# A change to a kernel

A Trainium2 kernel in Tile for eight cores. Each change is traced through the code before it is run; then its result is given, and at the end why.

## The inputs

From the reference program:

~~~python
D_MODEL = 1024
BATCH = 1
SEQ = 512
DEPTH = 2
N_A_LAYERS = DEPTH // 2
N_B_LAYERS = DEPTH - N_A_LAYERS
HEAD_DIM = 64
MIX_WIDTH = D_MODEL
MEM_HEADS = 4
MEM_WIDTH = MEM_HEADS * HEAD_DIM
MAIN_WIDTH = MIX_WIDTH - MEM_WIDTH
CHUNK = 128
A_GROUPS = 6
A_GROUP_DIM = MAIN_WIDTH // A_GROUPS
FOX_HEADS = MAIN_WIDTH // HEAD_DIM
Q_BLOCK = 128
N_MEM = 256
D_FF = -(-8 * D_MODEL // (3 * 256)) * 256
RMS_EPS = 1e-6
LN_EPS = 1e-5
FORGET_BIAS = 4.0
kernel_name = "yoco_gmlp_fox_memory_hybrid"
_drawn_inputs = setup_float32
def setup_float32(seed: int = 0) -> dict:
    key = jax.random.key(0)
    ks = jax.random.split(key, 24)
    f32 = jnp.float32
    def dense(k, shape, fan_in):
        return jax.random.normal(k, shape, f32) * (fan_in ** -0.5)
    def gain(k, shape):
        return 1.0 + 0.05 * jax.random.normal(k, shape, f32)
    x = jax.random.normal(ks[0], (BATCH, SEQ, D_MODEL), f32)
    mem = jax.random.normal(ks[1], (BATCH, N_MEM, D_MODEL), f32)
    w_shared_kv = jnp.concatenate([
        dense(ks[19], (D_MODEL, 2 * MAIN_WIDTH), D_MODEL),
        0.1 * dense(ks[20], (D_MODEL, FOX_HEADS), D_MODEL)], axis=-1)
    return {
        'x': x,
        'mem': mem,
        'ln_mix_pre': gain(ks[2], (DEPTH, D_MODEL)),
        'ln_mix_post': gain(ks[3], (DEPTH, D_MODEL)),
        'ln_ffn_pre': gain(ks[4], (DEPTH, D_MODEL)),
        'ln_ffn_post': gain(ks[5], (DEPTH, D_MODEL)),
        'ln_mem': gain(ks[6], (DEPTH, D_MODEL)),
        'w_mem_kv': dense(ks[7], (DEPTH, D_MODEL, 2 * MEM_WIDTH), D_MODEL),
        'w_out': dense(ks[8], (DEPTH, MIX_WIDTH, D_MODEL), MIX_WIDTH),
        'w_ffn_gate': dense(ks[9], (DEPTH, D_MODEL, D_FF), D_MODEL),
        'w_ffn_up': dense(ks[10], (DEPTH, D_MODEL, D_FF), D_MODEL),
        'w_ffn_down': dense(ks[11], (DEPTH, D_FF, D_MODEL), D_FF),
        'w_in_a': dense(ks[12], (N_A_LAYERS, D_MODEL, 2 * MAIN_WIDTH + MEM_WIDTH), D_MODEL),
        'w_spatial': dense(ks[13], (N_A_LAYERS, A_GROUPS, CHUNK, CHUNK), CHUNK),
        'b_spatial': 1.0 + 0.05 * jax.random.normal(ks[14], (N_A_LAYERS, A_GROUPS, CHUNK), f32),
        'ln_v_g': gain(ks[15], (N_A_LAYERS, MAIN_WIDTH)),
        'ln_v_b': 0.02 * jax.random.normal(ks[16], (N_A_LAYERS, MAIN_WIDTH), f32),
        'ln_shared': gain(ks[17], (D_MODEL,)),
        'w_shared_kv': w_shared_kv,
        'b_forget': FORGET_BIAS + 0.1 * jax.random.normal(ks[18], (FOX_HEADS,), f32),
        'w_in_b': dense(ks[21], (N_B_LAYERS, D_MODEL, MAIN_WIDTH + MEM_WIDTH), D_MODEL),
    }
def setup_float32(seed=0):
    import zlib
    import numpy as np
    out = dict(_drawn_inputs(seed))
    spreads = {}
    factors = {'ln_mem': 5.18,
     'ln_v_b': 5.969,
     'b_forget': 28.472,
     'b_spatial': 2.788,
     'ln_v_g': 4.021,
     'ln_shared': 8.0}
    for name, (base, spread) in spreads.items():
        noise = np.random.default_rng([zlib.crc32(name.encode()), seed]).standard_normal(out[name].shape)
        drawn = base * np.exp(spread * noise) if base else spread * noise
        out[name] = jnp.asarray(drawn.astype(out[name].dtype))
    for name, factor in factors.items():
        out[name] = (out[name] * factor).astype(out[name].dtype)
    return out
def setup_inputs():
    return {k: jnp.asarray(v).astype(jnp.bfloat16) for k, v in setup_float32(0).items()}
~~~

## The kernel

This version passes the check below. Parts that the changes do not touch are left out, as marked.

~~~python
import functools
import numpy as np
import concourse.bass as bass
from concourse import mybir
from concourse.libnrt import PhysicalAddress, get_dma_mask_from_physical, logical_to_physical_core_id
BF = mybir.dt.bfloat16
F32 = mybir.dt.float32
A = mybir.AluOpType
AF = mybir.ActivationFunctionType
AX = mybir.AxisListType
NODE = 128
NEG = -1.0e30
def input_shard_spec():
    q = ("core_b", "hbm")
    return {
        "w_ffn_gate": (None, None, q),
        "w_ffn_up": (None, None, q),
        "w_ffn_down": (None, q, None),
    }
@functools.cache
def phys_table(node4):
    return [logical_to_physical_core_id(lg, node4, trn_type="TRN2") for lg in range(NODE)]
@functools.cache
def reach(a, b):
    return get_dma_mask_from_physical(a, b)
def bf16(a):
    import ml_dtypes
    return np.asarray(a, dtype=np.float32).astype(ml_dtypes.bfloat16)
# ... lines 29 to 44 left out
def kernel(tc, ins, outs):
# ... lines 46 to 48 left out
    cdram = nc.inline_tensor(consts_np, name="kconsts")
    mdram = nc.inline_tensor(masks_np, name="kmasks")
# ... lines 51 to 59 left out
    ):
        def wt(shape, dt, name):
            return W.tile(shape, dt, name=name)
        def st(shape, dt, name):
            n = int(np.prod(shape[1:])) * (4 if dt == F32 else 2)
            for size, bufs in ((512, 4), (768, 6), (1024, 7), (1536, 5), (2048, 3)):
                if size // 2 < n <= size and n >= 300:
                    big = S.tile([128, size // 4], F32, name=name, tag="c%d" % size, bufs=bufs)
                    v = big[0:shape[0], 0:(n + 3) // 4]
                    if dt != F32:
                        v = v.bitcast(dt)
                    if len(shape) == 3:
                        v = v.rearrange("p (a b) -> p a b", a=shape[1])
                    return v
            return S.tile(shape, dt, name=name, tag=name)
        def pa(shape, dt, name):
            return PA.tile(shape, dt, name=name, tag="a")
        xt = [wt([128, 1024], BF, f"x{i}") for i in range(2)]
        xo = [wt([32, 1024], BF, f"xo{i}") for i in range(2)]
        cons = wt([128, 640], BF, "cons")
        ident = cons[:, 0:128]
        triu = cons[:, 128:256]
        mask = wt([128, 768], BF, "mask")
        wv0 = wt([128, 8, 256], BF, "wv0")
        wuq = wt([128, 8, 256], BF, "wuq")
        mem = wt([128, 2, 1024], BF, "mem")
        wmk = [wt([128, 8, 128], BF, f"wmk{l}") for l in range(2)]
        wsp = wt([128, 3, 128], BF, "wsp")
        brow = wt([1, 3, 128], BF, "brow")
        gstk = wt([88, 128], BF, "gstk")
        lnv = wt([128, 2, 192], BF, "lnv")
        wo = [wt([128, 2, 1024], BF, f"wo{l}") for l in range(2)]
        wgu = [wt([128, 8, 1408], BF, f"wgu{l}") for l in range(2)]
        wd = [wt([128, 6, 1024], BF, f"wd{l}") for l in range(2)]
        wkf = wt([128, 8, 195], BF, "wkf")
        wv1 = wv0
        wq1 = wuq
        bfg = wt([67, 1], BF, "bfg")
        kp = lambda ap: ap.rearrange("(k p) c -> p k c", p=128)
        sp = nc.sync
        rowx = [g * 128, (3 - g) * 128]
        X = ins["x"][0]
        act = nc.scalar
        gains = [("ln_mix_pre", 0), ("ln_mem", 1), ("ln_mix_post", 2), ("ln_ffn_pre", 3), ("ln_ffn_post", 4)]
        def load_gain(eng, n, i):
            eng.dma_start(out=gstk[16 * i:16 * i + 16, :], in_=ins[n].rearrange("l (k p) -> (l k) p", p=128))
        act.dma_start(out=cons[:, 0:256], in_=cdram[:, 0:256])
        load_gain(act, *gains[0])
        load_gain(act, *gains[1])
        sp.dma_start(out=xt[0][:], in_=X[bass.ds(rowx[0], 128), :])
        sp.dma_start(out=wv0[:], in_=kp(ins["w_in_a"][0, :, bass.ds(768 + t * 192, 256)]))
        sp.dma_start(out=wuq[:], in_=kp(ins["w_in_a"][0, :, bass.ds(t * 192, 256)]))
        sp.dma_start(out=xt[1][:], in_=X[bass.ds(rowx[1], 128), :])
        sp.dma_start(out=mem[:], in_=ins["mem"][0].rearrange("(m p) d -> p m d", p=128))
        sp.dma_start(out=lnv[:, 0, :], in_=ins["ln_v_g"][0:1, bass.ds(t * 192, 192)].to_broadcast([128, 192]))
        sp.dma_start(out=lnv[:, 1, :], in_=ins["ln_v_b"][0:1, bass.ds(t * 192, 192)].to_broadcast([128, 192]))
        for j in range(3):
            gi = (t * 3 + j) // 2
            sp.dma_start(out=wsp[:, j, :], in_=ins["w_spatial"][0, bass.ds(gi, 1)].rearrange("a t s -> t (a s)"))
            sp.dma_start(out=brow[0:1, j, :], in_=ins["b_spatial"][0, bass.ds(gi, 1), :])
        def load_wmk(l):
            for v in range(2):
                sp.dma_start(out=wmk[l][:, :, 64 * v:64 * v + 64],
                             in_=kp(ins["w_mem_kv"][l, :, bass.ds(256 * v + t * 64, 64)]))
        load_wmk(0)
        sp.dma_start(out=wuq[:, :, 192:256], in_=kp(ins["w_in_a"][0, :, bass.ds(1536 + t * 64, 64)]))
        for i in range(2):
            sp.dma_start(out=xo[i][:], in_=X[bass.ds(rowx[i] + t * 32, 32), :])
        for n, i in gains[2:]:
            load_gain(sp, n, i)
        sp.dma_start(out=gstk[80:88, :], in_=ins["ln_shared"].rearrange("(k p) -> k p", p=128))
        def load_wo(l):
            w = ins["w_out"][l]
            sp.dma_start(out=wo[l][:, 0, :], in_=w[bass.ds(t * 192, 128), :])
            sp.dma_start(out=wo[l][0:64, 1, :], in_=w[bass.ds(t * 192 + 128, 64), :])
            sp.dma_start(out=wo[l][64:128, 1, :], in_=w[bass.ds(768 + t * 64, 64), :])
        def load_ffn(l):
            wg = ins["w_ffn_gate"][l].rearrange("(k p) c -> p k c", p=128)
            wu = ins["w_ffn_up"][l].rearrange("(k p) c -> p k c", p=128)
            parts = 1 + l
            for k in range(8):
                for q in range(parts):
                    n = 704 // parts
                    sp.dma_start(out=wgu[l][:, k, n * q:n * q + n], in_=wg[:, k, n * q:n * q + n])
            sp.dma_start(out=wgu[l][:, :, 704:768], in_=wu[:, :, 640:704])
            for k in range(8):
                for q in range(parts):
                    n = 640 // parts
                    sp.dma_start(out=wgu[l][:, k, 768 + n * q:768 + n * q + n], in_=wu[:, k, n * q:n * q + n])
            for k in range(6):
                for q in range(parts):
                    n = 1024 // parts
                    r = 128 if k < 5 else 64
                    sp.dma_start(out=wd[l][0:r, k, n * q:n * q + n],
                                 in_=ins["w_ffn_down"][l, 128 * k:128 * k + r, n * q:n * q + n])
        load_wo(0)
        load_ffn(0)
        skv = ins["w_shared_kv"]
        sp.dma_start(out=wkf[:, :, 0:192], in_=kp(skv[:, bass.ds(t * 192, 192)]))
        sp.dma_start(out=wkf[:, :, 192:195], in_=kp(skv[:, bass.ds(1536 + t * 3, 3)]))
        sp.dma_start(out=bfg[64:67, :], in_=ins["b_forget"][bass.ds(t * 3, 3)].unsqueeze(1))
        sp.dma_start(out=cons[:, 256:640], in_=cdram[:, 256:640])
        sp.dma_start(out=mask[:], in_=mdram[bass.ds(g, 1)].rearrange("a p c -> p (a c)"))
        load_wo(1)
        load_wmk(1)
        load_ffn(1)
        nc.scalar.preload_act_table_set("gelu_apprx_tanh_and_others")
        mhalf = wt([128, 32], F32, "mhalf")
        nc.vector.memset(mhalf[:], -0.5)
        ones = wt([128, 128], BF, "ones")
        nc.vector.memset(ones[:], 1.0)
        onesf = wt([128, 128], F32, "onesf")
# ... lines 172 to 176 left out
        gT = wt([128, 88], F32, "gT")
        gps0 = pa([128, 32], BF, "gps0")
        nc.tensor.transpose(gps0[:], gstk[0:32, :], ident[0:32, 0:32])
        nc.vector.tensor_copy(gT[:, 0:32], gps0[:])
        def prep_gains():
            gps = pa([128, 88], BF, "gps")
            nc.tensor.transpose(gps[:], gstk[:], ident[0:88, 0:88])
            nc.vector.tensor_copy(gT[:, 32:88], gps[:, 32:88])
        GI = {"mix_pre": 0, "mem": 1, "mix_post": 2, "ffn_pre": 3, "ffn_post": 4}
        def gain(n, l):
            i = GI[n]
            return gT[:, 16 * i + 8 * l:16 * i + 8 * l + 8]
        wsT = wt([128, 3, 128], BF, "wsT")
        def prep_spatial():
            wps = pa([128, 3, 128], BF, "wps")
            for j in range(3):
                nc.tensor.transpose(wps[:, j, :], wsp[:, j, :], ident)
            nc.vector.tensor_tensor(wsT[:], wps[:], triu.unsqueeze(1).to_broadcast([128, 3, 128]), op=A.mult)
        eps_r = wt([128, 1], F32, "eps_r")
        eps_l = wt([128, 1], F32, "eps_l")
        nc.vector.memset(eps_r[:], 1e-6)
        nc.vector.memset(eps_l[:], 1e-5)
        def rstd_act(ss, shape, scale, eps, name):
            ln = st(shape, F32, name + "l")
            nc.scalar.activation(ln[:], ss, AF.Ln, bias=eps[0:shape[0], :], scale=scale)
            r = st(shape, F32, name + "r")
            nc.scalar.activation(r[:], ln[:], AF.Exp, scale=-0.5)
            return r
        def rstd(ss, shape, scale, eps, name):
            v = st(shape, F32, name + "v")
            nc.vector.tensor_scalar(v[:], ss, scale, eps, op0=A.mult, op1=A.add)
            r = st(shape, F32, name + "r")
            nc.gpsimd.tensor_tensor(r[:], v[:], mhalf[0:shape[0], 0:shape[1]], op=A.pow)
            return r
        def row_rstd(src, name):
            junk = st([128, 1024], BF, "xh")
            ss = st([128, 1], F32, name + "ss")
            nc.scalar.activation(junk[:], src, AF.Square, accum_out=ss[:])
            return rstd(ss[:], [128, 1], 1.0 / 1024, 1e-6, name)
        def row_bc(r, dst):
            diag = st([128, 128], F32, "diag")
            nc.vector.tensor_scalar(diag[:], idf[:], r[:], None, op0=A.mult)
            ps = PS.tile([128, 128], F32, name="rbps", tag="s")
            nc.tensor.matmul(ps[:], onesf[:], diag[:], start=True, stop=True)
            nc.scalar.copy(dst, ps[:])
        def raw_T(src, dst, gcol):
            ps = pa([128, 8, 128], BF, "xps")
            for k in range(8):
                nc.tensor.transpose(ps[:, k, :], src[:, 128 * k:128 * k + 128], ident)
            for hf in range(2):
                c = slice(4 * hf, 4 * hf + 4)
                if gcol is None:
                    (nc.scalar.copy if hf else nc.vector.tensor_copy)(dst[:, c, :], ps[:, c, :])
                else:
                    nc.vector.tensor_tensor(dst[:, c, :], ps[:, c, :],
                                            gcol[:, c].unsqueeze(2).to_broadcast([128, 4, 128]), op=A.mult)
        hT = [wt([128, 8, 32], F32, f"hT{i}") for i in range(2)]
        def load_res(i):
            ps = PS.tile([128, 8, 32], BF, name="rps", tag="s")
            for k in range(8):
                nc.tensor.transpose(ps[:, k, :], xo[i][:, 128 * k:128 * k + 128], ident[0:32, 0:32])
            nc.vector.tensor_copy(hT[i][:], ps[:])
        st_src = [wt([128, 2], F32, f"stsrc{i}") for i in range(2)]
        st_rcv = [wt([128, 4, 2], F32, f"strcv{i}") for i in range(2)]
        rs_src = [[wt([128, 2, 4, 4, 32], BF, f"rss{b}{i}") for i in range(2)] for b in range(2)] * 2
        rs_rcv = [[wt([128, 2, 4, 128], BF, f"rsr{b}{i}") for i in range(2)] for b in range(1)] * 4
        ag_src = [[wt([128, 8, 32], BF, f"ags{b}{i}") for i in range(2)] for b in range(3)]
        ag_rcv = [[wt([128, 4, 8, 32], BF, f"agr{b}{i}") for i in range(2)] for b in range(1)] * 3
        k_src = [wt([128, 2, 128], BF, f"ksrc{i}") for i in range(2)]
# ... lines 246 to 257 left out
        ) as cc:
            sem_it = iter(cc.sems)
            def exchange(plan, acquire, expected=1500):
                sem = next(sem_it)
                total = None
                for arm in tc.SwitchCoreId([mybir.EngineType.Pool], n=4 * NODE):
                    tab = phys_table(arm.node_id_4)
                    lg = arm.logical % NODE
                    me = arm.pa.phys
                    assert tab[lg] == me
                    chip = lg - lg % 8
                    todo = plan(lg % 4, lg % 8 // 4)
                    masks = [None] * len(todo)
                    taken = 0
                    order = sorted(range(len(todo)), key=lambda n: bin(reach(me, tab[chip + todo[n][0]])).count("1"))
                    for n in order:
                        free = reach(me, tab[chip + todo[n][0]]) & ~taken
                        engs = [e for e in range(16) if free >> e & 1][:todo[n][3]]
                        assert len(engs) == todo[n][3]
                        masks[n] = sum(1 << e for e in engs)
                        taken |= masks[n]
                    tr = []
                    for (dst, d_ap, s_ap, _), m in zip(todo, masks):
                        pa_ = PhysicalAddress.from_phys(tab[chip + dst])
                        tr.append(bass.RemoteDMATransfer(
                            dma_engine_mask=m, srcs=[bass.Src(s_ap)],
                            dsts=[bass.Dst(d_ap, rid=pa_.rid, pnc=pa_.pnc, write_sem=sem.sem)]))
                    cc.remote_dma_fused(tr)
                    incs = sum(x[3] for x in todo)
                    assert total in (None, incs)
                    total = incs
                cc.wait_inc(sem, total, acquire=acquire, expected_ns=expected)
            def quad(fn_dst, fn_src):
                def plan(tt, gg):
                    return [(4 * gg + r, fn_dst(tt), fn_src(r), 4) for r in range(4)]
                return plan
            def outproj(b, i, lhs, rhs, ks, scale):
                ys = [PY.tile([128, 4, 128], F32, name="y", tag="y") for _ in range(2)]
                for si, kset in enumerate(ks):
                    for m in range(8):
                        for n, (k, kk) in enumerate(kset):
                            nc.tensor.matmul(ys[m // 4][:, m % 4, :], lhs[0:kk, k, 128 * m:128 * m + 128], rhs[0:kk, k, :],
                                             start=(si == 0 and n == 0 and m % 4 == 0),
                                             stop=(si == len(ks) - 1 and n == len(kset) - 1 and m % 4 == 3))
                for half in range(2):
                    dst = rs_src[b][i][:, half].rearrange("p r m j -> p m r j")
                    src = ys[half][:].rearrange("p m (r j) -> p m r j", r=4)
                    cut = 4 if half == 0 else 2
                    nc.scalar.activation(dst[:, 0:cut], src[:, 0:cut], AF.Copy, scale=scale)
                    if cut < 4:
                        nc.vector.tensor_scalar(dst[:, cut:4], src[:, cut:4], scale, None, op0=A.mult)
                    exchange(quad(lambda tt: rs_rcv[b][i][:, half, tt, :],
                                  lambda r: rs_src[b][i][:, half, r, :, :].rearrange("p m j -> p (m j)")),
                             [rs_rcv[b][i][:, half, :, :]])
            def colsum(src, name):
                sq = st([128, 8, 32], BF, name + "sq")
                nc.scalar.activation(sq[:], src, AF.Square)
                ss = PS.tile([128, 32], F32, name=name + "ss", tag="s")
                for k in range(8):
                    nc.tensor.matmul(ss[:], ones[:], sq[:, k, :], start=(k == 0), stop=(k == 7))
                return rstd_act(ss[:], [128, 32], 1.0 / 1024, eps_r, name)
            def bc(r):
                return r[:].unsqueeze(1).to_broadcast([128, 8, 32])
            def gbc(gn):
                return gn.unsqueeze(2).to_broadcast([128, 8, 32])
            def boundary(b, i, g_post, g_pre):
                rc = rs_rcv[b][i]
                y = st([128, 8, 32], F32, "yb")
                for hf in range(2):
                    s2 = st([128, 2, 128], F32, "s2")
                    nc.vector.tensor_tensor(s2[:], rc[:, hf, 0:2, :], rc[:, hf, 2:4, :], op=A.add)
                    nc.vector.tensor_tensor(y[:, 4 * hf:4 * hf + 4, :].rearrange("p m j -> p (m j)"),
                                            s2[:, 0, :], s2[:, 1, :], op=A.add)
                r1 = colsum(y[:], "c1")
                yg = st([128, 8, 32], F32, "yg")
                nc.vector.tensor_tensor(yg[:], y[:], gbc(g_post), op=A.mult)
                tt = st([128, 8, 32], F32, "tt")
                nc.vector.tensor_tensor(tt[:], yg[:], bc(r1), op=A.mult)
                nc.vector.tensor_tensor(hT[i][:], hT[i][:], tt[:], op=A.add)
                if b == 3:
                    return
                r2 = colsum(hT[i][:], "c2")
                if g_pre is not None:
                    hg = st([128, 8, 32], F32, "hg")
                    nc.vector.tensor_tensor(hg[:], hT[i][:], gbc(g_pre), op=A.mult)
                    hg = hg[:]
                else:
                    hg = hT[i][:]
                nc.vector.tensor_tensor(ag_src[b][i][:], hg, bc(r2), op=A.mult)
                exchange(quad(lambda t_: ag_rcv[b][i][:, t_, :, :].rearrange("p k j -> p (k j)"),
                              lambda r: ag_src[b][i][:].rearrange("p k j -> p (k j)")),
                         [ag_rcv[b][i][:]])
            memT = wt([128, 8, 256], BF, "memT")
            kTm = [wt([128, 256], F32, f"kTm{l}") for l in range(2)]
            vm = [wt([128, 2, 64], BF, f"vm{l}") for l in range(2)]
            rmc = wt([128, 2], F32, "rmc")
            rmb = wt([128, 256], F32, "rmb")
            def prep_mem():
                for m in range(2):
                    raw_T(mem[:, m, :], memT[:, :, 128 * m:128 * m + 128], None)
                    r = row_rstd(mem[:, m, :], "mn")
                    nc.vector.tensor_copy(rmc[:, m:m + 1], r[:])
                    row_bc(r, rmb[:, 128 * m:128 * m + 128])
            def prep_memkv(l):
                nc.vector.tensor_tensor(wmk[l][:], wmk[l][:], gain("mem", l).unsqueeze(2).to_broadcast([128, 8, 128]), op=A.mult)
                ps = pa([128, 256], F32, "mk")
                for k in range(8):
                    nc.tensor.matmul(ps[64:128, :], wmk[l][:, k, 0:64], memT[:, k, :], start=(k == 0), stop=(k == 7))
                nc.vector.tensor_tensor(kTm[l][64:128, :], ps[64:128, :], rmb[64:128, :], op=A.mult)
                pv = pa([128, 2, 64], F32, "mv")
                for m in range(2):
                    for k in range(8):
                        nc.tensor.matmul(pv[:, m, :], memT[:, k, 128 * m:128 * m + 128], wmk[l][:, k, 64:128],
                                         start=(k == 0), stop=(k == 7))
                for m in range(2):
                    nc.scalar.activation(vm[l][:, m, :], pv[:, m, :], AF.Copy, scale=rmc[:, m:m + 1])
            def softmax_pv(lg, n, vlist, oslice, name):
                mx = st([128, 1], F32, name + "mx")
                nc.vector.reduce_max(mx[:], lg, axis=AX.X)
                nm = st([128, 1], F32, name + "nm")
                nc.vector.tensor_scalar(nm[:], mx[:], -0.125, None, op0=A.mult)
                p = st([128, n], F32, name + "p")
                sm = st([128, 1], F32, name + "sm")
                nc.scalar.activation(p[:], lg, AF.Exp, bias=nm[:], scale=0.125, accum_out=sm[:])
                ri = st([128, 1], F32, name + "ri")
                nc.vector.reciprocal(ri[:], sm[:])
                pn = st([128, n], BF, name + "pn")
                nc.vector.tensor_scalar(pn[:], p[:], ri[:], None, op0=A.mult)
                nt = n // 128
                pt = pa([128, nt, 128], BF, name + "pt")
                for j in range(nt):
                    nc.tensor.transpose(pt[:, j, :], pn[:, 128 * j:128 * j + 128], ident)
                pts = st([128, nt, 128], BF, name + "pts")
                nc.vector.tensor_copy(pts[:], pt[:])
                for j in range(nt):
                    nc.tensor.matmul(oslice, vlist[j], pts[:, j, :], start=(j == 0), stop=(j == nt - 1))
            def mem_attn(l, q, o, name):
                lg = pa([128, 256], F32, "mlg")
                nc.tensor.matmul(lg[:], q, kTm[l][64:128, :], start=True, stop=True)
                softmax_pv(lg[:], 256, [vm[l][:, m, :] for m in range(2)], o, name)
            aT = [wt([128, 8, 128], BF, f"aT{i}") for i in range(2)]
            gv = [wt([128, 192], F32, f"gv{i}") for i in range(2)]
            ug = [wt([128, 2, 128], BF, f"ug{i}") for i in range(2)]
            rbc = [wt([128, 128], F32, f"rbc{i}") for i in range(2)]
            q0 = [wt([128, 128], F32, f"q0{i}") for i in range(2)]
            mix = [[wt([128, 2, 128], BF, f"mix{l}{i}") for i in range(2)] for l in range(2)]
            def l0_proj(i):
                raw_T(xt[i], aT[i], gain("mix_pre", 0))
                r = row_rstd(xt[i][:], "xn")
                pv = pa([128, 192], F32, "pv")
                for k in range(8):
                    nc.tensor.matmul(pv[:], aT[i][:, k, :], wv0[:, k, 0:192], start=(k == 0), stop=(k == 7))
                nc.scalar.activation(gv[i][:], pv[:], AF.Gelu_apprx_tanh, scale=r[:], accum_out=st_src[i][:, 0:1])
                junk = st([128, 192], BF, "junkv")
                nc.scalar.activation(junk[:], gv[i][:], AF.Square, accum_out=st_src[i][:, 1:2])
                exchange(quad(lambda tt: st_rcv[i][:, tt, :], lambda r: st_src[i][:]), [st_rcv[i][:]], expected=1200)
                row_bc(r, rbc[i][:])
                pu = pa([128, 2, 128], F32, "pu")
                for c in range(2):
                    for k in range(8):
                        nc.tensor.matmul(pu[:, c, :], wuq[:, k, 128 * c:128 * c + 128], aT[i][:, k, :],
                                         start=(k == 0), stop=(k == 7))
                un = st([128, 2, 128], F32, "un")
                nc.vector.tensor_tensor(un[:], pu[:], rbc[i][:].unsqueeze(1).to_broadcast([128, 2, 128]), op=A.mult)
                nc.vector.tensor_copy(q0[i][64:128, :], un[64:128, 1, :])
                return nc.scalar.activation(ug[i][:], un[:], AF.Gelu_apprx_tanh)
            def l0_mem(i):
                o = PS.tile([128, 128], F32, name="om", tag="s")
                mem_attn(0, q0[i][64:128, :], o[64:128, :], "m0")
                nc.vector.tensor_copy(mix[0][i][64:128, 1, :], o[64:128, :])
            def l0_mix(i):
                r4 = st_rcv[i]
                t2 = st([128, 2, 2], F32, "t2")
                nc.vector.tensor_tensor(t2[:], r4[:, 0:2, :], r4[:, 2:4, :], op=A.add)
                mv = st([128, 2], F32, "mv2")
                nc.vector.tensor_tensor(mv[:], t2[:, 0, :], t2[:, 1, :], op=A.add)
                nc.vector.tensor_scalar(mv[:], mv[:], 1.0 / 768, None, op0=A.mult)
                m2 = st([128, 1], F32, "m2")
                nc.vector.tensor_tensor(m2[:], mv[:, 0:1], mv[:, 0:1], op=A.mult)
                var = st([128, 1], F32, "var")
                nc.vector.tensor_tensor(var[:], mv[:, 1:2], m2[:], op=A.subtract)
                r = rstd_act(var[:], [128, 1], 1.0, eps_l, "lv")
                a1 = st([128, 192], F32, "a1")
                nc.vector.scalar_tensor_tensor(out=a1[:], in0=gv[i][:], scalar=mv[:, 0:1], in1=lnv[:, 0, :],
                                               op0=A.subtract, op1=A.mult)
                vn = st([128, 192], BF, "vn")
                nc.vector.scalar_tensor_tensor(out=vn[:], in0=a1[:], scalar=r[:], in1=lnv[:, 1, :],
                                               op0=A.mult, op1=A.add)
                s = pa([128, 2, 128], F32, "sps")
                for j in range(3):
                    o = s[64 * (j % 2):64 * (j % 2) + 64, j // 2, :]
                    nc.tensor.matmul(o, vn[:, 64 * j:64 * j + 64], wsT[:, j, :], start=True, stop=False)
                    nc.tensor.matmul(o, ones[0:1, 0:64], brow[0:1, j, :], start=False, stop=True)
                nc.vector.tensor_tensor(mix[0][i][:, 0, :], ug[i][:, 0, :], s[:, 0, :], op=A.mult)
                nc.vector.tensor_tensor(mix[0][i][0:64, 1, :], ug[i][0:64, 1, :], s[0:64, 1, :], op=A.mult)
            def l0_out(i):
                outproj(0, i, wo[0], mix[0][i], [[(0, 128), (1, 128)]], 1.0)
            def ffn(l, i):
                f = ag_rcv[2 * l][i]
                h = st([128, 6, 128], BF, "ffh")
                for half in range(2):
                    pg = pa([128, 3, 128], F32, "pg")
                    pu = pa([128, 3, 128], F32, "pu2")
                    for c in range(3):
                        col = 128 * (3 * half + c)
                        for k in range(8):
                            nc.tensor.matmul(pg[:, c, :], wgu[l][:, k, col:col + 128], f[:, :, k, :],
                                             start=(k == 0), stop=(k == 7))
                    nu = 3 - half
                    for c in range(nu):
                        col = 768 + 128 * (3 * half + c)
                        for k in range(8):
                            nc.tensor.matmul(pu[:, c, :], wgu[l][:, k, col:col + 128], f[:, :, k, :],
                                             start=(k == 0), stop=(k == 7))
                    sg = st([128, 3, 128], F32, "sg")
                    e = st([128, 3, 128], F32, "ffe")
                    nc.scalar.activation(e[:], pg[:], AF.Exp, scale=-1.0)
                    ln = st([128, 3, 128], F32, "ffn")
                    nc.scalar.activation(ln[:], e[:], AF.Ln, bias=1.0)
                    nc.scalar.activation(sg[:], ln[:], AF.Exp, scale=-1.0)
                    t1 = st([128, 3, 128], F32, "t1")
                    nc.vector.tensor_tensor(t1[:], sg[:], pg[:], op=A.mult)
                    nc.vector.tensor_tensor(h[:, 3 * half:3 * half + nu, :], t1[:, 0:nu, :], pu[:, 0:nu, :], op=A.mult)
                    if half == 1:
                        nc.vector.tensor_tensor(h[0:64, 5, :], t1[0:64, 2, :], pg[64:128, 2, :], op=A.mult)
                outproj(2 * l + 1, i, wd[l], h, [[(0, 128), (1, 128), (2, 128)], [(3, 128), (4, 128), (5, 64)]], 1.0)
            def scale_l1_weights():
                for k in range(8):
                    nc.vector.tensor_scalar(wkf[:, k, :], wkf[:, k, :], gT[:, 80 + k:81 + k], None, op0=A.mult)
                    nc.vector.tensor_scalar(wv1[:, k, 0:192], wv1[:, k, 0:192], gT[:, 80 + k:81 + k], None, op0=A.mult)
                    nc.vector.tensor_scalar(wq1[:, k, :], wq1[:, k, :], gT[:, 8 + k:9 + k], None, op0=A.mult)
            bff = wt([67, 1], F32, "bff")
            q1 = [wt([128, 2, 128], BF, f"q1{i}") for i in range(2)]
            def l1_proj(i):
                a = ag_rcv[1][i]
                pk = pa([128, 2, 128], F32, "pk")
                for c, w_ in ((1, 67), (0, 128)):
                    for k in range(8):
                        nc.tensor.matmul(pk[0:w_, c, :], wkf[:, k, 128 * c:128 * c + w_], a[:, :, k, :],
                                         start=(k == 0), stop=(k == 7))
                z = st([67, 4, 128], F32, "fz")
                fr = slice(64, 67)
                nc.vector.tensor_scalar(z[fr, 0, :], pk[fr, 1, :], bff[fr, :], None, op0=A.add)
                nc.vector.tensor_scalar(z[fr, 1, :], z[fr, 0, :], -1.0, None, op0=A.mult)
                nc.vector.tensor_tensor(z[fr, 1, :], z[fr, 1, :], z[fr, 0, :], op=A.max)
                nc.scalar.activation(z[fr, 2, :], z[fr, 1, :], AF.Exp, scale=-1.0)
                nc.scalar.activation(z[fr, 3, :], z[fr, 2, :], AF.Ln, bias=1.0)
                nc.vector.tensor_scalar(z[fr, 0, :], z[fr, 0, :], 0.0, None, op0=A.min)
                nc.vector.tensor_tensor(f_src[i][fr, :], z[fr, 0, :], z[fr, 3, :], op=A.subtract)
                nc.scalar.copy(k_src[i][:, 0, :], pk[:, 0, :])
                nc.scalar.copy(k_src[i][0:64, 1, :], pk[0:64, 1, :])
                ac = st([128, 8, 128], BF, "ac")
                nc.vector.tensor_copy(ac[:].rearrange("p k (r j) -> p k r j", r=4), a[:].rearrange("p r k j -> p k r j"))
                pv = pa([128, 192], F32, "pv1")
                for k in range(8):
                    nc.tensor.matmul(pv[:], ac[:, k, :], wv1[:, k, 0:192], start=(k == 0), stop=(k == 7))
                nc.scalar.copy(v_src[i][:], pv[:])
                def plan(tt, gg):
                    slot = gg if i == 0 else 1 - gg
                    res = []
                    for d in range(2):
                        dst = 4 * d + tt
                        res.append((dst, k_all[i][:, slot, :, :].rearrange("p c s -> p (c s)"),
                                    k_src[i][:].rearrange("p c s -> p (c s)"), 4))
                        res.append((dst, v_all[i][:, slot, :], v_src[i][:], 3))
                        res.append((dst, f_all[i][64:67, slot, :], f_src[i][64:67, :], 1))
                    return res
                exchange(plan, [k_all[i][:], v_all[i][:], f_all[i][:]], expected=2200)
                pq = pa([128, 2, 128], F32, "pq")
                for c in range(2):
                    for k in range(8):
                        nc.tensor.matmul(pq[:, c, :], wq1[:, k, 128 * c:128 * c + 128], a[:, :, k, :],
                                         start=(k == 0), stop=(k == 7))
                nc.vector.tensor_copy(q1[i][:], pq[:])
                nc.scalar.copy(q0[i][64:128, :], pq[64:128, 1, :])
            cum = wt([67, 512], F32, "cum")
            def l1_cum(i):
                fr = slice(64, 67)
                cs = slice(256 * i, 256 * i + 256)
                fs = f_all[i][fr, :, :].rearrange("p a s -> p (a s)")
                init = 0.0 if i == 0 else cum[fr, 255:256]
                nc.vector.tensor_tensor_scan(cum[fr, cs], ones[fr, 0:1].to_broadcast([3, 256]), fs, init, op0=A.mult, op1=A.add)
                r3 = [st([67, 256], F32, "csr") for _ in range(3)]
                nc.vector.tensor_scalar(r3[0][fr, :], cum[fr, cs], -8.0, None, op0=A.mult)
                nc.vector.tensor_copy(csp[0:3, cs], r3[0][fr, :])
                nc.vector.tensor_tensor(r3[1][fr, :], r3[0][fr, :], csp[0:3, cs], op=A.subtract)
                nc.vector.tensor_copy(csp[32:35, cs], r3[1][fr, :])
                nc.vector.tensor_tensor(r3[2][fr, :], r3[1][fr, :], csp[32:35, cs], op=A.subtract)
                nc.vector.tensor_copy(csp[64:67, cs], r3[2][fr, :])
            def l1_attn(i):
                n = 256 if i == 0 else 512
                mk = mask[:, 0:256] if i == 0 else mask[:, 256:768]
                op = PS.tile([128, 2, 128], F32, name="op", tag="s")
                for h in range(3):
                    ps_ = slice(64 * (h % 2), 64 * (h % 2) + 64)
                    c = h // 2
                    lg = pa([128, n], F32, "lg")
                    nc.tensor.matmul(lg[:], ident, mk, start=True, stop=False)
                    nc.tensor.matmul(lg[:], cons[0:96, 256 + 128 * h:384 + 128 * h], csp[:, 0:n], start=False, stop=False)
                    for b in range(n // 256):
                        nc.tensor.matmul(lg[:, 256 * b:256 * b + 256], q1[i][ps_, c, :], k_all[b][ps_, :, c, :],
                                         start=False, stop=(b == n // 256 - 1))
                    vl = [v_all[j // 2][:, j % 2, 64 * h:64 * h + 64] for j in range(n // 128)]
                    softmax_pv(lg[:], n, vl, op[ps_, c, :], "f%d" % i)
                mem_attn(1, q0[i][64:128, :], op[64:128, 1, :], "m1")
                nc.vector.tensor_copy(mix[1][i][:], op[:])
            def l1_out(i):
                outproj(2, i, wo[1], mix[1][i], [[(0, 128), (1, 128)]], 1.0)
            def final(i):
                hb = st([128, 8, 32], BF, "hb")
                nc.vector.tensor_copy(hb[:], hT[i][:])
                ps = PS.tile([32, 8, 128], BF, name="fps", tag="s")
                for k in range(8):
                    nc.tensor.transpose(ps[:, k, :], hb[:, k, :], ident)
                nc.vector.tensor_copy(o_src[i][:], ps[:].rearrange("p k f -> p (k f)"))
                def plan(tt, gg):
                    slot = gg if i == 0 else 1 - gg
                    return [(d, o_all[i][32 * tt:32 * tt + 32, slot, :], o_src[i][:], 2) for d in range(8)]
                exchange(plan, [o_all[i][:]], expected=2500)
                nc.sync.dma_start(out=out[0, 256 * i:256 * i + 256, :].rearrange("(a p) d -> p a d", p=128), in_=o_all[i][:])
            nc.vector.memset(k_src[0][64:128, 1, :], 0.0)
            nc.vector.memset(k_src[1][64:128, 1, :], 0.0)
            l0_proj(0)
            prep_gains()
            prep_spatial()
            prep_mem()
            last = l0_proj(1)
            with tc.issue_after(last.ins):
                table = nc.scalar.preload_act_table_set("natural_log_exp_and_others")
            prep_memkv(0)
            sp.dma_start(out=wv1[:, :, 0:192], in_=kp(skv[:, bass.ds(768 + t * 192, 192)]))
            sp.dma_start(out=wq1[:, :, 0:192], in_=kp(ins["w_in_b"][0, :, bass.ds(t * 192, 192)]))
            sp.dma_start(out=wq1[:, :, 192:256], in_=kp(ins["w_in_b"][0, :, bass.ds(768 + t * 64, 64)]))
            load_res(0)
            load_res(1)
            for i in range(2):
                if i == 0:
                    with tc.issue_after(table.ins):
                        l0_mem(i)
                        l0_mix(i)
                else:
                    l0_mem(i)
                    l0_mix(i)
                l0_out(i)
            for i in range(2):
                boundary(0, i, gain("mix_post", 0), gain("ffn_pre", 0))
                ffn(0, i)
            nc.vector.tensor_copy(bff[64:67, :], bfg[64:67, :])
            scale_l1_weights()
            prep_memkv(1)
            for i in range(2):
                boundary(1, i, gain("ffn_post", 0), None)
                l1_proj(i)
            for i in range(2):
                l1_cum(i)
                l1_attn(i)
                l1_out(i)
            for i in range(2):
                boundary(2, i, gain("mix_post", 1), gain("ffn_pre", 1))
                ffn(1, i)
            for i in range(2):
                boundary(3, i, gain("ffn_post", 1), None)
                final(i)
~~~

## The check

Each version is built for the chip and then run in the instruction-level simulator with its race detector on. The run must end, and the outputs must be finite and agree with the reference within bounds. A version can fail by a data race, a semaphore race, a deadlock, NaN or inf, wrong values, a read of memory that it has not written, or a refusal by the build. The simulator fills memory that was never written with NaN and refuses most reads of bytes that still belong to an earlier tile. Tile gives a tile its slot at its first write; tiles of one tag take their slots in the order in which the code first writes them, while other ready work may be reordered; a deadlock over slots is found when the kernel is built.

## Change 1, to the kernel above

~~~diff
--- before.py
+++ after.py
@@ -82,6 +82,7 @@
         mask = wt([128, 768], BF, "mask")
         wv0 = wt([128, 8, 256], BF, "wv0")
         wuq = wt([128, 8, 256], BF, "wuq")
+        wq0 = wt([128, 8, 64], BF, "wq0")
         mem = wt([128, 2, 1024], BF, "mem")
         wmk = [wt([128, 8, 128], BF, f"wmk{l}") for l in range(2)]
         wsp = wt([128, 3, 128], BF, "wsp")
@@ -108,9 +109,9 @@
         load_gain(act, *gains[1])
         sp.dma_start(out=xt[0][:], in_=X[bass.ds(rowx[0], 128), :])
         sp.dma_start(out=wv0[:], in_=kp(ins["w_in_a"][0, :, bass.ds(768 + t * 192, 256)]))
+        sp.dma_start(out=xt[1][:], in_=X[bass.ds(rowx[1], 128), :])
         sp.dma_start(out=wuq[:], in_=kp(ins["w_in_a"][0, :, bass.ds(t * 192, 256)]))
-        sp.dma_start(out=xt[1][:], in_=X[bass.ds(rowx[1], 128), :])
-        sp.dma_start(out=mem[:], in_=ins["mem"][0].rearrange("(m p) d -> p m d", p=128))
+        sp.dma_start(out=wq0[:], in_=kp(ins["w_in_a"][0, :, bass.ds(1536 + t * 64, 64)]))
         sp.dma_start(out=lnv[:, 0, :], in_=ins["ln_v_g"][0:1, bass.ds(t * 192, 192)].to_broadcast([128, 192]))
         sp.dma_start(out=lnv[:, 1, :], in_=ins["ln_v_b"][0:1, bass.ds(t * 192, 192)].to_broadcast([128, 192]))
         for j in range(3):
@@ -121,8 +122,8 @@
             for v in range(2):
                 sp.dma_start(out=wmk[l][:, :, 64 * v:64 * v + 64],
                              in_=kp(ins["w_mem_kv"][l, :, bass.ds(256 * v + t * 64, 64)]))
+        sp.dma_start(out=mem[:], in_=ins["mem"][0].rearrange("(m p) d -> p m d", p=128))
         load_wmk(0)
-        sp.dma_start(out=wuq[:, :, 192:256], in_=kp(ins["w_in_a"][0, :, bass.ds(1536 + t * 64, 64)]))
         for i in range(2):
             sp.dma_start(out=xo[i][:], in_=X[bass.ds(rowx[i] + t * 32, 32), :])
         for n, i in gains[2:]:
@@ -155,14 +156,11 @@
         load_wo(0)
         load_ffn(0)
         skv = ins["w_shared_kv"]
-        sp.dma_start(out=wkf[:, :, 0:192], in_=kp(skv[:, bass.ds(t * 192, 192)]))
+        load_wmk(1)
+        for k in range(4):
+            sp.dma_start(out=wkf[:, 2 * k:2 * k + 2, 0:192], in_=kp(skv[:, bass.ds(t * 192, 192)])[:, 2 * k:2 * k + 2, :])
         sp.dma_start(out=wkf[:, :, 192:195], in_=kp(skv[:, bass.ds(1536 + t * 3, 3)]))
         sp.dma_start(out=bfg[64:67, :], in_=ins["b_forget"][bass.ds(t * 3, 3)].unsqueeze(1))
-        sp.dma_start(out=cons[:, 256:640], in_=cdram[:, 256:640])
-        sp.dma_start(out=mask[:], in_=mdram[bass.ds(g, 1)].rearrange("a p c -> p (a c)"))
-        load_wo(1)
-        load_wmk(1)
-        load_ffn(1)
         nc.scalar.preload_act_table_set("gelu_apprx_tanh_and_others")
         mhalf = wt([128, 32], F32, "mhalf")
         nc.vector.memset(mhalf[:], -0.5)
@@ -299,16 +297,17 @@
                             nc.tensor.matmul(ys[m // 4][:, m % 4, :], lhs[0:kk, k, 128 * m:128 * m + 128], rhs[0:kk, k, :],
                                              start=(si == 0 and n == 0 and m % 4 == 0),
                                              stop=(si == len(ks) - 1 and n == len(kset) - 1 and m % 4 == 3))
-                for half in range(2):
-                    dst = rs_src[b][i][:, half].rearrange("p r m j -> p m r j")
-                    src = ys[half][:].rearrange("p m (r j) -> p m r j", r=4)
-                    cut = 4 if half == 0 else 2
-                    nc.scalar.activation(dst[:, 0:cut], src[:, 0:cut], AF.Copy, scale=scale)
-                    if cut < 4:
-                        nc.vector.tensor_scalar(dst[:, cut:4], src[:, cut:4], scale, None, op0=A.mult)
-                    exchange(quad(lambda tt: rs_rcv[b][i][:, half, tt, :],
-                                  lambda r: rs_src[b][i][:, half, r, :, :].rearrange("p m j -> p (m j)")),
-                             [rs_rcv[b][i][:, half, :, :]])
+                with tc.high_priority():
+                    for half in range(2):
+                        dst = rs_src[b][i][:, half].rearrange("p r m j -> p m r j")
+                        src = ys[half][:].rearrange("p m (r j) -> p m r j", r=4)
+                        cut = 4 if half == 0 else 2
+                        nc.scalar.activation(dst[:, 0:cut], src[:, 0:cut], AF.Copy, scale=scale)
+                        if cut < 4:
+                            nc.vector.tensor_scalar(dst[:, cut:4], src[:, cut:4], scale, None, op0=A.mult)
+                        exchange(quad(lambda tt: rs_rcv[b][i][:, half, tt, :],
+                                      lambda r: rs_src[b][i][:, half, r, :, :].rearrange("p m j -> p (m j)")),
+                                 [rs_rcv[b][i][:, half, :, :]])
             def colsum(src, name):
                 sq = st([128, 8, 32], BF, name + "sq")
                 nc.scalar.activation(sq[:], src, AF.Square)
@@ -320,7 +319,10 @@
                 return r[:].unsqueeze(1).to_broadcast([128, 8, 32])
             def gbc(gn):
                 return gn.unsqueeze(2).to_broadcast([128, 8, 32])
-            def boundary(b, i, g_post, g_pre):
+            def boundary(*args):
+                with tc.high_priority():
+                    boundary_(*args)
+            def boundary_(b, i, g_post, g_pre):
                 rc = rs_rcv[b][i]
                 y = st([128, 8, 32], F32, "yb")
                 for hf in range(2):
@@ -371,7 +373,7 @@
                                          start=(k == 0), stop=(k == 7))
                 for m in range(2):
                     nc.scalar.activation(vm[l][:, m, :], pv[:, m, :], AF.Copy, scale=rmc[:, m:m + 1])
-            def softmax_pv(lg, n, vlist, oslice, name):
+            def softmax(lg, n, name):
                 mx = st([128, 1], F32, name + "mx")
                 nc.vector.reduce_max(mx[:], lg, axis=AX.X)
                 nm = st([128, 1], F32, name + "nm")
@@ -383,18 +385,22 @@
                 nc.vector.reciprocal(ri[:], sm[:])
                 pn = st([128, n], BF, name + "pn")
                 nc.vector.tensor_scalar(pn[:], p[:], ri[:], None, op0=A.mult)
+                return pn
+            def pv_out(pn, n, vlist, oslice, name, eng):
                 nt = n // 128
-                pt = pa([128, nt, 128], BF, name + "pt")
+                pt = PY.tile([128, nt, 128], BF, name=name + "pt", tag="y")
                 for j in range(nt):
                     nc.tensor.transpose(pt[:, j, :], pn[:, 128 * j:128 * j + 128], ident)
                 pts = st([128, nt, 128], BF, name + "pts")
-                nc.vector.tensor_copy(pts[:], pt[:])
+                eng(pts[:], pt[:])
                 for j in range(nt):
                     nc.tensor.matmul(oslice, vlist[j], pts[:, j, :], start=(j == 0), stop=(j == nt - 1))
-            def mem_attn(l, q, o, name):
+            def mem_logits(l, q):
                 lg = pa([128, 256], F32, "mlg")
                 nc.tensor.matmul(lg[:], q, kTm[l][64:128, :], start=True, stop=True)
-                softmax_pv(lg[:], 256, [vm[l][:, m, :] for m in range(2)], o, name)
+                return lg
+            def mem_v(l):
+                return [vm[l][:, m, :] for m in range(2)]
             aT = [wt([128, 8, 128], BF, f"aT{i}") for i in range(2)]
             gv = [wt([128, 192], F32, f"gv{i}") for i in range(2)]
             ug = [wt([128, 2, 128], BF, f"ug{i}") for i in range(2)]
@@ -413,17 +419,18 @@
                 exchange(quad(lambda tt: st_rcv[i][:, tt, :], lambda r: st_src[i][:]), [st_rcv[i][:]], expected=1200)
                 row_bc(r, rbc[i][:])
                 pu = pa([128, 2, 128], F32, "pu")
-                for c in range(2):
+                for o, w in ((pu[:, 0, :], lambda k: wuq[:, k, 0:128]), (pu[0:64, 1, :], lambda k: wuq[:, k, 128:192]),
+                             (pu[64:128, 1, :], lambda k: wq0[:, k, :])):
                     for k in range(8):
-                        nc.tensor.matmul(pu[:, c, :], wuq[:, k, 128 * c:128 * c + 128], aT[i][:, k, :],
-                                         start=(k == 0), stop=(k == 7))
+                        nc.tensor.matmul(o, w(k), aT[i][:, k, :], start=(k == 0), stop=(k == 7))
                 un = st([128, 2, 128], F32, "un")
                 nc.vector.tensor_tensor(un[:], pu[:], rbc[i][:].unsqueeze(1).to_broadcast([128, 2, 128]), op=A.mult)
                 nc.vector.tensor_copy(q0[i][64:128, :], un[64:128, 1, :])
                 return nc.scalar.activation(ug[i][:], un[:], AF.Gelu_apprx_tanh)
             def l0_mem(i):
                 o = PS.tile([128, 128], F32, name="om", tag="s")
-                mem_attn(0, q0[i][64:128, :], o[64:128, :], "m0")
+                pn = softmax(mem_logits(0, q0[i][64:128, :])[:], 256, "m0")
+                pv_out(pn, 256, mem_v(0), o[64:128, :], "m0", nc.vector.tensor_copy)
                 nc.vector.tensor_copy(mix[0][i][64:128, 1, :], o[64:128, :])
             def l0_mix(i):
                 r4 = st_rcv[i]
@@ -436,7 +443,7 @@
                 nc.vector.tensor_tensor(m2[:], mv[:, 0:1], mv[:, 0:1], op=A.mult)
                 var = st([128, 1], F32, "var")
                 nc.vector.tensor_tensor(var[:], mv[:, 1:2], m2[:], op=A.subtract)
-                r = rstd_act(var[:], [128, 1], 1.0, eps_l, "lv")
+                r = rstd(var[:], [128, 1], 1.0, 1e-5, "lv")
                 a1 = st([128, 192], F32, "a1")
                 nc.vector.scalar_tensor_tensor(out=a1[:], in0=gv[i][:], scalar=mv[:, 0:1], in1=lnv[:, 0, :],
                                                op0=A.subtract, op1=A.mult)
@@ -548,6 +555,7 @@
                 n = 256 if i == 0 else 512
                 mk = mask[:, 0:256] if i == 0 else mask[:, 256:768]
                 op = PS.tile([128, 2, 128], F32, name="op", tag="s")
+                lgs = []
                 for h in range(3):
                     ps_ = slice(64 * (h % 2), 64 * (h % 2) + 64)
                     c = h // 2
@@ -557,9 +565,15 @@
                     for b in range(n // 256):
                         nc.tensor.matmul(lg[:, 256 * b:256 * b + 256], q1[i][ps_, c, :], k_all[b][ps_, :, c, :],
                                          start=False, stop=(b == n // 256 - 1))
+                    lgs.append(lg)
+                mlg = mem_logits(1, q0[i][64:128, :])
+                pns = [softmax(lg[:], n, "f%d" % i) for lg in lgs]
+                pns.append(softmax(mlg[:], 256, "m1"))
+                for h in range(3):
+                    ps_ = slice(64 * (h % 2), 64 * (h % 2) + 64)
                     vl = [v_all[j // 2][:, j % 2, 64 * h:64 * h + 64] for j in range(n // 128)]
-                    softmax_pv(lg[:], n, vl, op[ps_, c, :], "f%d" % i)
-                mem_attn(1, q0[i][64:128, :], op[64:128, 1, :], "m1")
+                    pv_out(pns[h], n, vl, op[ps_, h // 2, :], "f%d" % i, nc.vector.tensor_copy if h != 1 else nc.scalar.copy)
+                pv_out(pns[3], 256, mem_v(1), op[64:128, 1, :], "m1", nc.scalar.copy)
                 nc.vector.tensor_copy(mix[1][i][:], op[:])
             def l1_out(i):
                 outproj(2, i, wo[1], mix[1][i], [[(0, 128), (1, 128)]], 1.0)
@@ -575,36 +589,41 @@
                     return [(d, o_all[i][32 * tt:32 * tt + 32, slot, :], o_src[i][:], 2) for d in range(8)]
                 exchange(plan, [o_all[i][:]], expected=2500)
                 nc.sync.dma_start(out=out[0, 256 * i:256 * i + 256, :].rearrange("(a p) d -> p a d", p=128), in_=o_all[i][:])
-            nc.vector.memset(k_src[0][64:128, 1, :], 0.0)
-            nc.vector.memset(k_src[1][64:128, 1, :], 0.0)
-            l0_proj(0)
-            prep_gains()
-            prep_spatial()
-            prep_mem()
+            with tc.high_priority():
+                l0_proj(0)
             last = l0_proj(1)
             with tc.issue_after(last.ins):
                 table = nc.scalar.preload_act_table_set("natural_log_exp_and_others")
-            prep_memkv(0)
-            sp.dma_start(out=wv1[:, :, 0:192], in_=kp(skv[:, bass.ds(768 + t * 192, 192)]))
-            sp.dma_start(out=wq1[:, :, 0:192], in_=kp(ins["w_in_b"][0, :, bass.ds(t * 192, 192)]))
+            with tc.issue_after(table.ins):
+                prep_spatial()
+                prep_gains()
+                prep_mem()
+                prep_memkv(0)
+                load_res(0)
+                load_res(1)
+                l0_mem(0)
+                with tc.high_priority():
+                    l0_mix(0)
+            l0_out(0)
+            l0_mem(1)
+            l0_mix(1)
+            l0_out(1)
+            for k in range(2):
+                sp.dma_start(out=wv1[:, 4 * k:4 * k + 4, 0:192], in_=kp(skv[:, bass.ds(768 + t * 192, 192)])[:, 4 * k:4 * k + 4, :])
+            for k in range(2):
+                sp.dma_start(out=wq1[:, 4 * k:4 * k + 4, 0:192], in_=kp(ins["w_in_b"][0, :, bass.ds(t * 192, 192)])[:, 4 * k:4 * k + 4, :])
             sp.dma_start(out=wq1[:, :, 192:256], in_=kp(ins["w_in_b"][0, :, bass.ds(768 + t * 64, 64)]))
-            load_res(0)
-            load_res(1)
-            for i in range(2):
-                if i == 0:
-                    with tc.issue_after(table.ins):
-                        l0_mem(i)
-                        l0_mix(i)
-                else:
-                    l0_mem(i)
-                    l0_mix(i)
-                l0_out(i)
-            for i in range(2):
-                boundary(0, i, gain("mix_post", 0), gain("ffn_pre", 0))
-                ffn(0, i)
+            sp.dma_start(out=cons[:, 256:640], in_=cdram[:, 256:640])
+            sp.dma_start(out=mask[:], in_=mdram[bass.ds(g, 1)].rearrange("a p c -> p (a c)"))
+            load_wo(1)
+            load_ffn(1)
+            boundary(0, 0, gain("mix_post", 0), gain("ffn_pre", 0))
+            boundary(0, 1, gain("mix_post", 0), gain("ffn_pre", 0))
+            prep_memkv(1)
+            ffn(0, 0)
             nc.vector.tensor_copy(bff[64:67, :], bfg[64:67, :])
             scale_l1_weights()
-            prep_memkv(1)
+            ffn(0, 1)
             for i in range(2):
                 boundary(1, i, gain("ffn_post", 0), None)
                 l1_proj(i)
~~~

### Trace

1. Hunks in order.
   - New tile `wq0` [128,8,64] BF, 1024 bytes per partition.
   - `xt[1]` loads earlier; `wq0` gets columns 1536+64t; `mem` loads later; the overwrite of `wuq[:, :, 192:256]` goes.
   - `load_wmk(1)` is earlier, `wkf` loads in four k-pairs, and `cons[:, 256:640]`, `mask`, `load_wo(1)`, `load_ffn(1)` leave this spot.
   - The evacuation in `outproj` and all of `boundary` sit under `tc.high_priority()`.
   - `softmax_pv` splits into `softmax` and `pv_out`; `pt` moves from tag "a" to tag "y".
   - `pu` in `l0_proj` becomes three matmul groups.
   - `l0_mix` uses `rstd` in place of `rstd_act`.
   - `l1_attn` forms four logits, then four softmaxes, then four `pv_out` calls.
   - The main sequence is reordered, the moved loads reappear, and both `memset` lines on `k_src[i][64:128, 1, :]` go.

2. `wq0`: is it written before its first read? `sp.dma_start(out=wq0[:], ...)` fills all 8×64 columns from 1536+64t, at most 1728..1791 for t=3, inside 2·768+256=1792. `wuq` columns 0..191 come from the first load; columns 192..255 are no longer read in layer 0. The later `wq1` loads fill 0:192 in two k-halves and 192:256 in full before `scale_l1_weights`. Those loads overwrite `wuq` and `wv0` after the matmuls of `l0_proj(1)` in code order, so Tile tracks the write-after-read.

3. `pu`: do three groups in one bank break each other? Group 0 writes `pu[:, 0, :]` on all four quadrants, group 1 `pu[0:64, 1, :]` on quadrants 0 and 1, group 2 `pu[64:128, 1, :]` on quadrants 2 and 3. The Trainium skill's PSUM page says that `start` clears bits, not data, on the bank and the written quadrants. Group 1 clears bits of the finished group 0 only, and groups 1 and 2 share no quadrant. Output starts of 0 and 64 are legal column tiles.

4. Moved loads: does any reader come ahead of its load? `load_wmk(1)` precedes `prep_memkv(1)`. The four `wkf` pieces cover k=0..7, with 192:195 loaded separately. `cons[:, 256:640]` and `mask` are first read in `l1_attn`, `wo[1]` in `l1_out`, and `wgu[1]`, `wd[1]` in `ffn(1, i)`; all follow the new loads. `mem` precedes `prep_mem`. Every writer stands before its reader.

5. `rstd(var[:], [128, 1], 1.0, 1e-5, "lv")`: VectorE writes `v`, GpSimd raises it with `mhalf[0:128, 0:1]`, which is memset to -0.5. Both operands are SBUF, so GpSimd may read them. The value is (var+1e-5)^-0.5 as before. `eps_l` merely loses its reader.

6. Slots in `l1_attn(0)`. `pn` with n=256 in BF is 512 bytes, tag c512, four bufs. Four `pn` tiles are live, then `pts` of h=0 is the fifth tile of that tag. Can it wait for ever? Its slot comes free when the transposes of `pns[0]` have read it, and `eng(pts[:], pt[:])` needs exactly those transposes. The fifth tile waits on nothing that waits on it, and the next three go the same way.

7. Slots in `l1_attn(1)`. `p` is 2048 bytes, c2048 with three bufs, released by each `pn` write. The `pn` tiles are 1024 bytes: three in c1024, with `m1`'s `p` a fourth and its `pn` in c512. The seven c1024 bufs suffice. The `lg` tiles and `mlg` in tag "a" are released by their own Exp, which needs no later logits tile, so fewer than four banks would only delay `mlg`.

8. Tag "y": `pt` is nt·128·2 bytes, at most 1024, inside a bank. `outproj` already holds two y tiles. First writes follow code order: `l0_mem(0)`'s `pt`, the two `ys` of `l0_out(0)`, `l0_mem(1)`'s `pt`. The `ys` are released by the copies before the exchange, so no cycle forms. `nc.scalar.copy` may read PSUM and write SBUF.

9. PSUM groups in `op`: h=2 with `start` on partitions 0:64, c=1 clears bits for h=0, whose sum is complete. `m1` on 64:128, c=1 does the same to h=1. The data stays.

10. Cross-core reuse under the new order. `rs_rcv` is one pair of buffers for all b. Can a peer's `ffn(0, 0)` output land before `boundary(0, 0)` has read? The peer's `ffn` needs this core's gather from `ag_src[0][0]`, which is computed after both halves of `rc` were read. `ag_rcv` for b=1 likewise follows the peer's `ffn` output, which follows its reads. Doing `boundary(0, 1)` before `ffn(0, 0)` alters neither chain. Each exchange still takes its own `next(sem_it)`, in the same number, and all cores run one program.

11. `issue_after(table.ins)` adds edges on ACT only; the preload waits for nothing that the block's ACT work makes. High priority changes rank, not dependencies.

12. The removed memsets: who now writes `k_src[i][64:128, 1, :]`? `l1_proj` has `nc.scalar.copy(k_src[i][:, 0, :], pk[:, 0, :])` and `nc.scalar.copy(k_src[i][0:64, 1, :], pk[0:64, 1, :])`. These cover 128 partitions of c=0 and 64 of c=1. Partitions 64..127 of c=1, 256 bytes each, keep no printed writer. Each `k_src[i]` is its own `wt` tile, so nothing else fills it under that name.

13. Who reads them? The plan's first entry sends `k_src[i][:].rearrange("p c s -> p (c s)")`, all 128 partitions × 256 elements, to two cores. So on i=0, and again on i=1, the remote DMA reads 64×128 elements of never-written, NaN-filled bytes. This holds on every core and every schedule.

14. Does the NaN reach arithmetic? `k_all[b][ps_, :, c, :]` is read at (0:64, c=0), (64:128, c=0) and (0:64, c=1). The hole is (64:128, c=1), which no matmul takes. Outputs would therefore stay finite, and the fault is the DMA's read itself. Lines after `k_src` are left out, so a fill there cannot be excluded; the passing code's own explicit zeroing of exactly that quarter suggests none exists.

15. Space: growth is 1 KiB, small. `const_arrays` is partly left out and unaffected.

16. Weighing: steps 2 to 11 close. The one certain fault is step 13: the exchange of `k_src[0]` in layer 1 reads a quarter that nothing printed writes. Values would be unharmed, which leaves some chance that the copy is tolerated. The forecast is a refused read of never-written memory at the first `l1_proj` exchange.

Verdict before the run: it reads memory that it has not written, or goes out of bounds (chance of passing: 21 in 100).

### Result

The version read memory that it had not written, or went out of bounds.

~~~text
concourse.bass_interp.WorkerFailure: Worker process crashed during simulation: 5 (exit code 1), 6 (exit code 1), 7 (exit code 1), 8 (exit code 1)
Worker 5 raised RuntimeError: Attempt to read data for sbuf tensor ksrc0_234 (id: 59) accessed memory that's partially uninitialized
(The other workers' errors are in this exception's `raised`, and on stderr.)
~~~

## Trying a fix

Steps 12 and 13 found this fault. The message names `ksrc0_234`, the tile `k_src[0]`, as partially uninitialized: its quarter `[64:128, 1, :]` lost its `memset`. `k_src[1]` has the same hole. Restoring both fills before the first `l1_proj` leaves every reordering of the change intact.

~~~diff
--- before.py
+++ after.py
@@ -590,4 +590,6 @@
                 exchange(plan, [o_all[i][:]], expected=2500)
                 nc.sync.dma_start(out=out[0, 256 * i:256 * i + 256, :].rearrange("(a p) d -> p a d", p=128), in_=o_all[i][:])
+            nc.vector.memset(k_src[0][64:128, 1, :], 0.0)
+            nc.vector.memset(k_src[1][64:128, 1, :], 0.0)
             with tc.high_priority():
                 l0_proj(0)
~~~

The two fills write the missing 64 partitions of c=1 in both source tiles; the two copies in `l1_proj` write the rest, so the remote reads find every byte written. No slot or byte of space is added. What remains is a second fault that the stop hid: a slot deadlock is excluded since the build passed, but layer 1, the reused `rs_rcv` and `ag_rcv` and the final exchange had not finished running under the new order. Chance of passing: 85 in 100.

The patched version passed the check.

The run bears out the cause: with both quarters filled before `l0_proj(0)`, the version passes, though it was not run on a chip. The patch cures the fault without touching the check and adds no order between the moved parts; the bytes sent are now zeros. It gives up only the removal of the two `memset` lines on VectorE. No single hunk of the reordering was tested alone, so none is proven on its own.

## Why change 1 failed

The deciding rule is the stated check: a version can fail by a read of memory that it has not written. A send reads its whole source, whether or not a receiver uses each byte. Before the change the two `memset` lines on `k_src[i][64:128, 1, :]` protected the exchange, since the copies in `l1_proj` fill only the other three quarters.

On a chip the stale quarter would be copied into `k_all[i][64:128, slot, 1, :]`. By the printed code no matmul takes it, so it enters no arithmetic and only the checker objects; no chip run shows it (not run).

The trace in hindsight. Steps 12 and 13 decided it, and step 14 rightly found that no matmul takes that quarter.

The result settles the doubt of step 14 about a fill in the left-out lines after `k_src`: none covered the quarter. Step 7 left the bank count for tag "a" open, since the pool lines are left out. Its c1024 count omits the three `pts` tiles of n=512, 1024 bytes each; with them the call has seven tiles of that tag, so the seven bufs still suffice. Step 15 names `const_arrays`, which appears nowhere in the printed code. The patched version passed with the other changes closed in steps 2 to 11 in place, which bears them out together in simulation, not one by one.

To carry over. When a change removes the initial fill of a tile, compare the region that the remaining writes cover with the region that each DMA or exchange sends, even where no arithmetic uses the difference.
